# A change to a kernel

A Trainium2 kernel in Tile for eight cores. Each change is traced through the code before it is run; then its result is given, and at the end why.

## The inputs

From the reference program:

~~~python
D_MODEL = 1024
BATCH = 1
SEQ = 2048
DEPTH = 1
HEAD_DIM = D_MODEL // 16
ATTN_HEADS = 6
ATTN_WIDTH = ATTN_HEADS * HEAD_DIM
ATTN_PATTERNS = ((128, 1), (512, 4), (2048, 16))
HEADS_PER_PATTERN = ATTN_HEADS // len(ATTN_PATTERNS)
CONV_GROUPS = 4
CONV_WIDTH = CONV_GROUPS * HEAD_DIM
CONV_TAPS = 31
LRU_HEADS = 6
LRU_WIDTH = LRU_HEADS * HEAD_DIM
LRU_CONV_TAPS = 4
LRU_C = 8.0
MIX_WIDTH = ATTN_WIDTH + CONV_WIDTH + LRU_WIDTH
D_FF = 4 * D_MODEL
RMS_EPS = 1e-6
LN_EPS = 1e-5
Q0 = 0
K0 = Q0 + ATTN_WIDTH
V0 = K0 + ATTN_WIDTH
CA0 = V0 + ATTN_WIDTH
CG0 = CA0 + CONV_WIDTH
LG0 = CG0 + CONV_WIDTH
LX0 = LG0 + LRU_WIDTH
IN_COLS = LX0 + LRU_WIDTH
kernel_name = "hymba_style_conv_dilattn_rglru_block"
_drawn_inputs = setup_float32
def setup_float32(seed: int = 0) -> dict:
    key = jax.random.key(0)
    ks = jax.random.split(key, 20)
    n = jax.random.normal
    f32 = jnp.float32
    x = n(ks[0], (BATCH, SEQ, D_MODEL), f32)
    norm1_g = 1.0 + 0.02 * n(ks[1], (DEPTH, D_MODEL), f32)
    w_in = n(ks[2], (DEPTH, D_MODEL, IN_COLS), f32) * D_MODEL ** -0.5
    conv_dw_w = n(ks[3], (DEPTH, CONV_TAPS, CONV_WIDTH), f32) * CONV_TAPS ** -0.5
    conv_dw_b = 0.02 * n(ks[4], (DEPTH, CONV_WIDTH), f32)
    conv_ln_g = 1.0 + 0.02 * n(ks[5], (DEPTH, CONV_WIDTH), f32)
    conv_ln_b = 0.02 * n(ks[6], (DEPTH, CONV_WIDTH), f32)
    lru_conv_w = n(ks[7], (DEPTH, LRU_CONV_TAPS, LRU_WIDTH), f32) * LRU_CONV_TAPS ** -0.5
    lru_conv_b = 0.02 * n(ks[8], (DEPTH, LRU_WIDTH), f32)
    blk = LRU_WIDTH // LRU_HEADS
    lru_wa = n(ks[9], (DEPTH, LRU_HEADS, blk, blk), f32) * blk ** -0.5
    lru_ba = 0.02 * n(ks[10], (DEPTH, LRU_WIDTH), f32)
    lru_wx = n(ks[11], (DEPTH, LRU_HEADS, blk, blk), f32) * blk ** -0.5
    lru_bx = 0.02 * n(ks[12], (DEPTH, LRU_WIDTH), f32)
    a_c = jax.random.uniform(ks[13], (DEPTH, LRU_WIDTH), f32, 0.9, 0.999)
    a0 = a_c ** (1.0 / LRU_C)
    lru_lambda = jnp.log(a0) - jnp.log1p(-a0)
    w_out = n(ks[14], (DEPTH, MIX_WIDTH, D_MODEL), f32) * MIX_WIDTH ** -0.5
    norm2_g = 1.0 + 0.02 * n(ks[15], (DEPTH, D_MODEL), f32)
    w_up = n(ks[16], (DEPTH, D_MODEL, D_FF), f32) * D_MODEL ** -0.5
    w_down = n(ks[17], (DEPTH, D_FF, D_MODEL), f32) * D_FF ** -0.5
    final_g = 1.0 + 0.02 * n(ks[18], (D_MODEL,), f32)
    return {"x": x, "norm1_g": norm1_g, "w_in": w_in, "conv_dw_w": conv_dw_w, "conv_dw_b": conv_dw_b,
            "conv_ln_g": conv_ln_g, "conv_ln_b": conv_ln_b, "lru_conv_w": lru_conv_w, "lru_conv_b": lru_conv_b,
            "lru_wa": lru_wa, "lru_ba": lru_ba, "lru_wx": lru_wx, "lru_bx": lru_bx, "lru_lambda": lru_lambda,
            "w_out": w_out, "norm2_g": norm2_g, "w_up": w_up, "w_down": w_down, "final_g": final_g}
def setup_float32(seed=0):
    import zlib
    import numpy as np
    out = dict(_drawn_inputs(seed))
    spreads = {}
    factors = {'norm1_g': 5.126,
     'conv_dw_b': 31.836,
     'conv_ln_g': 59.464,
     'conv_ln_b': 64.0,
     'lru_ba': 21.866,
     'lru_bx': 43.41,
     'norm2_g': 10.456,
     'final_g': 25.334,
     'lru_conv_b': 5.156}
    for name, (base, spread) in spreads.items():
        noise = np.random.default_rng([zlib.crc32(name.encode()), seed]).standard_normal(out[name].shape)
        drawn = base * np.exp(spread * noise) if base else spread * noise
        out[name] = __import__('jax').numpy.asarray(drawn.astype(out[name].dtype))
    for name, factor in factors.items():
        out[name] = (out[name] * factor).astype(out[name].dtype)
    return out
def setup_inputs():
    return {k: jnp.asarray(v).astype(jnp.bfloat16) for k, v in setup_float32(0).items()}
~~~

## The kernel

This version passes the check below.

~~~python
import numpy as np
import ml_dtypes
import concourse.bass as bass
import concourse.tile as tile
from concourse import mybir
from concourse.dve_ops import TENSOR_TENSOR_REDUCE_ADD_MIN
from concourse.libnrt import PhysicalAddress, get_dma_mask_from_physical, logical_to_physical_core_id
from concourse.kernels.custom_comms.mesh import (
    tile_mesh_allgather_device,
    tile_mesh_alltoall_device,
)
BF = mybir.dt.bfloat16
F32 = mybir.dt.float32
ACT = mybir.ActivationFunctionType
ALU = mybir.AluOpType
AX = mybir.AxisListType
GROUPS = [list(range(8))]
BIG = 1.0e30
D = 1024
def input_shard_spec():
    return {}
def _tables():
    p = np.arange(128)
    ident = np.eye(128, dtype=np.float32)
    nat = (p % 16) * 8 + p // 16
    perm = np.zeros((128, 128), np.float32)
    perm[p, nat] = 1.0
    def neg(dist, ok):
        return np.where(ok, -dist, -BIG).astype(np.float32)
    kk = np.arange(256)
    d1 = nat[:, None] + 128 - kk[None, :]
    t1 = np.zeros((2, 128, 2, 256), np.float32)
    for later in range(2):
        for a in range(2):
            t1[later, :, a] = neg(d1, (d1 >= 0) & (d1 <= 128) & ((kk >= 128) | (later + a > 0)))
    base = lambda a: 256 * (p % 8) + 128 * a + 8 * (p // 8)
    own = 8 * np.arange(256)
    t3 = np.zeros((128, 2, 256), np.float32)
    t2 = np.zeros((2, 128, 2, 512), np.float32)
    for a in range(2):
        dt = base(a)[:, None] - own[None, :]
        t3[:, a] = neg(dt // 16, (dt >= 0) & (dt % 16 == 0))
        for half in range(2):
            shift = 4 if half == 0 else -4
            d = np.concatenate([dt, dt - shift], axis=1)
            t2[half, :, a] = neg(d // 4, (d >= 0) & (d <= 512))
    flags = np.zeros((8, 128, 10), np.float32)
    for c in range(8):
        flags[c, :, 0] = -BIG if c == 0 else 0.0
        flags[c, :, 1] = 0.0 if c == 0 else 1.0
        if c > 0:
            flags[c, :, 2 + c - 1] = 1.0
    slopes = 2.0 ** (-8.0 * np.arange(1, 7) / 6)
    s = [float(slopes[h] * (1, 4, 16)[h // 2]) for h in range(6)]
    qs = np.zeros((128, 3), np.float32)
    for h in range(6):
        qs[(h % 2) * 64 : (h % 2) * 64 + 64, h // 2] = 0.125 / s[h]
    return ident, perm, t1, t2, t3, flags, s, qs
def kernel(tc, ins, outs):
    nc = tc.nc
    out = outs[0]
    bf = lambda a: np.ascontiguousarray(a).astype(ml_dtypes.bfloat16)
    ident_n, perm_n, t1_n, t2_n, t3_n, flags_n, slope, qs_n = _tables()
    i_ident = nc.inline_tensor(bf(ident_n), "c_ident")
    packed = np.concatenate(
        [perm_n, t3_n.reshape(128, 512)], axis=1
    )
    i_pack = nc.inline_tensor(bf(packed), "c_pack")
    i_id32 = nc.inline_tensor(bf(np.tile(np.eye(32, dtype=np.float32), (4, 1))), "c_idsmall")
    i_t1 = nc.inline_tensor(bf(t1_n), "c_tone")
    i_t2 = nc.inline_tensor(bf(t2_n), "c_ttwo")
    flags_n = np.concatenate([flags_n, np.broadcast_to(qs_n, (8, 128, 3))], axis=2)
    i_flags = nc.inline_tensor(np.ascontiguousarray(flags_n), "c_flags")
    x = ins["x"][0]
    w_in = ins["w_in"][0].rearrange("(k p) c -> p k c", p=128)
    w_out = ins["w_out"][0].rearrange("(k p) c -> p k c", p=128)
    w_up = ins["w_up"][0].rearrange("(k p) f -> p k f", p=128)
    w_down = ins["w_down"][0].rearrange("(f p) d -> p f d", p=128)
    pid = nc.sync.partition_id()
    from contextlib import ExitStack
    es = ExitStack()
    with es:
        P = lambda name, bufs=1, **k: es.enter_context(tc.tile_pool(name=name, bufs=bufs, **k))
        cp = P("const")
        wp = P("weights", 6)
        keep = P("keep")
        sm_ = P("small", 4)
        mes = ExitStack()
        es.callback(mes.close)
        M = lambda name, bufs=1, **k: mes.enter_context(tc.tile_pool(name=name, bufs=bufs, **k))
        xp = M("xraw", 5)
        wk = M("work", 2)
        big = M("big")
        pp = P("psum", 1, space=bass.MemoryType.PSUM)
        BANKS = {"z": 4, "S": 2}
        def bank(dtype=F32, tag="z"):
            return pp.tile([128, 512 if dtype == F32 else 1024], dtype, name=f"bank_{tag}", tag=tag, bufs=BANKS[tag])
        turned = pp.tile([128, 2, 512], BF, name="turned")
        summed = pp.tile([128, 4, 128], F32, name="summed")
        ident = cp.tile([128, 128], BF, name="ident")
        rows1 = cp.tile([11, 128], BF, name="rows1")
        nc.scalar.dma_start(rows1[0:8, :], ins["norm1_g"][0].rearrange("(a b) -> a b", b=128))
        nc.scalar.dma_start(rows1[8:11, :], ins["lru_lambda"][0].rearrange("(a b) -> a b", b=128))
        nc.scalar.dma_start(ident[:], i_ident[:])
        rows2 = cp.tile([76, 128], BF, name="rows2")
        nc.gpsimd.memset(rows2[:], 0.0)
        nc.gpsimd.dma_start(rows2[0:62, :], ins["conv_dw_w"][0].rearrange("k (t b) -> (k t) b", b=128))
        nc.gpsimd.dma_start(rows2[64:76, :], ins["lru_conv_w"][0].rearrange("k (t b) -> (k t) b", b=128))
        id32 = cp.tile([128, 32], BF, name="id32")
        nc.gpsimd.dma_start(id32[:], i_id32[:])
        xs_view = x.rearrange("(a p r) d -> r a p d", a=2, r=8)
        xn_view = x.rearrange("(b p) d -> b p d", p=128)
        def load_x(kind, a, dst=None):
            t = dst if dst is not None else xp.tile([128, D], BF, name="xr")
            if kind == "own":
                nc.sync.dma_start(t[:], xs_view[bass.ds(pid, 1), a][0])
            elif kind == "oth":
                nc.sync.dma_start(t[:], xs_view[bass.ds((pid + 4) % 8, 1), a][0])
            else:
                nc.sync.dma_start(t[:], xn_view[bass.ds((pid * 2 + (15 + a)) % 16, 1)][0])
            return t
        x_keep = [keep.tile([128, D], BF, name=f"xk{a}") for a in range(2)]
        xr_nat = [load_x("nat", 0)]
        xr_nat += [load_x("nat", 1 + a, x_keep[a]) for a in range(2)]
        manual = ExitStack()
        es.callback(manual.close)
        E = mybir.EngineType
        manual.enter_context(tc.manual_schedule(engines={E.PE, E.Activation, E.DVE, E.Pool}))
        ones = cp.tile([128, 128], BF, name="ones")
        nc.vector.memset(ones[:], 1.0 / 256)
        minus = cp.tile([128, 128], BF, name="minus")
        nc.vector.memset(minus[:], -1.0 / 256)
        uc2 = big.tile([128, 2, 292], BF, name="uc2")
        lneps = cp.tile([128, 1], F32, name="lneps")
        nc.vector.memset(lneps[:], 1e-5)
        nhalf = cp.tile([128, 2], F32, name="nhalf")
        nc.vector.memset(nhalf[:], -0.5)
        wab = cp.tile([128, 2, 3, 128], BF, name="wab")
        nc.vector.memset(wab[:], 0.0)
        nc.vector.memset(uc2[:, :, 288:292], 0.0)
        centre = cp.tile([128, 128], BF, name="centre")
        nc.vector.tensor_tensor(centre[:], ident[:], ones[:], ALU.subtract)
        ps = bank(BF)
        nc.tensor.transpose(ps[:, 0:11], rows1[:], ident[0:11, 0:11])
        g1c = cp.tile([128, 11], F32, name="g1c")
        nc.vector.tensor_copy(g1c[:], ps[:, 0:11])
        der = cp.tile([128, 32], F32, name="der")
        hba, hbx, sp, nsp, hlg, hlb = (slice(0, 3), slice(3, 6), slice(6, 9), slice(9, 12), slice(12, 14), slice(14, 16))
        dc = lambda s, i: der[:, s.start + i : s.start + i + 1]
        lam = g1c[:, 8:11]
        tmpc = cp.tile([128, 16], F32, name="tmpc")
        nc.vector.tensor_scalar(tmpc[:, 0:3], lam, -1.0, 0.0, ALU.mult, ALU.max)
        nc.vector.tensor_scalar(tmpc[:, 3:6], lam, 1.0, 0.0, ALU.mult, ALU.max)
        nc.vector.tensor_tensor(tmpc[:, 6:9], tmpc[:, 0:3], tmpc[:, 3:6], ALU.add)
        nc.scalar.activation(tmpc[:, 6:9], tmpc[:, 6:9], ACT.Exp, scale=-1.0)
        ps = bank(BF)
        nc.tensor.transpose(ps[:, 0:76], rows2[:], ident[0:76, 0:76])
        hcw = cp.tile([128, 64], BF, name="hcw")
        nc.vector.tensor_scalar_mul(hcw[:], ps[:, 0:64], 0.5)
        rw = cp.tile([128, 12], BF, name="rw")
        nc.vector.tensor_copy(rw[:], ps[:, 64:76])
        ps = bank()
        for g in range(8):
            taps = hcw[:].rearrange("p (q s t) -> p t s q", q=8, s=4)[:, g // 4]
            for s_ in range(4):
                nc.tensor.matmul(
                    ps[s_ * 32 : s_ * 32 + 32, g * 8 : g * 8 + 8],
                    ident[:, (g % 4) * 32 : (g % 4) * 32 + 32],
                    taps[:, s_, :],
                    start=True,
                    stop=True,
                    tile_position=(0, s_ * 32),
                )
        wc4 = cp.tile([128, 64], BF, name="wc4")
        nc.vector.tensor_copy(wc4[:], ps[:, 0:64])
        dcw = big.tile([128, 64, 32], BF, name="dcw")
        drw = cp.tile([128, 12, 128], BF, name="drw")
        def conv_taps(i):
            sl = slice(i * 16, i * 16 + 16)
            nc.vector.tensor_tensor(
                dcw[:, sl, :],
                id32[:].unsqueeze(1).broadcast_to([128, 16, 32]),
                wc4[:, sl].unsqueeze(2).broadcast_to([128, 16, 32]),
                ALU.mult,
            )
        def lru_taps(i):
            sl = slice(i * 4, i * 4 + 4)
            nc.vector.tensor_tensor(
                drw[:, sl, :],
                ident[:].unsqueeze(1).broadcast_to([128, 4, 128]),
                rw[:, sl].unsqueeze(2).broadcast_to([128, 4, 128]),
                ALU.mult,
            )
        rows = [cp.tile([n, 128], BF, name=f"rows_{n}") for n in (9, 14)]
        cols = cp.tile([128, 24], F32, name="cols")
        col = {}
        starts = (0, 9)
        fold = lambda nm: ins[nm][0].rearrange("(a b) -> a b", b=128)
        params = [
            ("rb", 3, fold("lru_conv_b")),
            ("ba", 3, fold("lru_ba")),
            ("bx", 3, fold("lru_bx")),
            ("cb", 2, fold("conv_dw_b")),
            ("lg", 2, fold("conv_ln_g")),
            ("lb", 2, fold("conv_ln_b")),
            ("g2", 8, fold("norm2_g")),
        ]
        def load_rows(some, part):
            at = 0
            for nm, n, src in some:
                nc.gpsimd.dma_start(rows[part][at : at + n, :], src)
                col[nm] = starts[part] + at
                at += n
        def turn_rows(part):
            n = (9, 14)[part]
            ps = bank(BF)
            nc.tensor.transpose(ps[:, 0:n], rows[part][:], ident[0:n, 0:n])
            nc.vector.tensor_copy(cols[:, starts[part] : starts[part] + n], ps[:, 0:n])
        def halve(s_, nm):
            n = s_.stop - s_.start
            nc.vector.tensor_scalar_mul(der[:, s_], cols[:, col[nm] : col[nm] + n], 0.5)
        load_rows(params[:3], 0)
        C = lambda nm, i=0: cols[:, col[nm] + i : col[nm] + i + 1]
        w_qk = wp.tile([128, 8, 768], BF, name="w_qk", tag="w")
        w_vc = wp.tile([128, 8, 896], BF, name="w_vc", tag="w")
        w_lr = wp.tile([128, 8, 768], BF, name="w_lr", tag="w")
        nc.sync.dma_start(w_lr[:, :, 384:768], w_in[:, :, 2048:2432])
        flags = cp.tile([128, 13], F32, name="flags")
        nc.sync.dma_start(flags[:], i_flags[bass.ds(pid, 1)][0])
        qs = flags[:, 10:13]
        xr_own = [load_x("own", a) for a in range(2)]
        for g, nm in enumerate(("lru_wa", "lru_wx")):
            for e in range(2):
                o = e * 64
                nc.sync.dma_start(
                    wab[o : o + 64, g, :, o : o + 64], ins[nm][0].rearrange("(t e) i o -> e i t o", e=2)[e]
                )
        nc.sync.dma_start(w_qk[:, :, 0:384], w_in[:, :, 0:384])
        nc.sync.dma_start(w_qk[:, :, 384:768], w_in[:, :, 384:768])
        pack = cp.tile([128, 640], BF, name="pack")
        nc.sync.dma_start(pack[:], i_pack[:])
        perm = pack[:, 0:128]
        tb3 = pack[:, 128:640].rearrange("p (a k) -> p a k", a=2)
        nc.sync.dma_start(w_vc[:, :, 0:384], w_in[:, :, 768:1152])
        xr_oth = [load_x("oth", a) for a in range(2)]
        nc.sync.dma_start(w_vc[:, :, 384:896], w_in[:, :, 1152:1664])
        tb2 = cp.tile([128, 2, 512], BF, name="tb2")
        nc.sync.dma_start(tb2[:], i_t2[bass.ds(pid // 4, 1)][0])
        tb1 = cp.tile([128, 2, 256], BF, name="tb1")
        nc.sync.dma_start(tb1[:], i_t1[bass.ds((pid + 7) // 8, 1)][0])
        nc.sync.dma_start(w_lr[:, :, 0:384], w_in[:, :, 1664:2048])
        w_o = wp.tile([128, 8, D], BF, name="w_o", tag="w")
        nc.sync.dma_start(w_o[:], w_out)
        w_u = []
        for j in range(4):
            t = wp.tile([128, 8, 1024], BF, name=f"w_u{j}", tag="w")
            nc.sync.dma_start(t[:], w_up[:, :, j * 1024 : (j + 1) * 1024])
            w_u.append(t)
        gf = cp.tile([128, D], BF, name="gf")
        nc.sync.dma_start(gf[:], ins["final_g"][:].partition_broadcast(128))
        xT = big.tile([128, 8, 896], BF, name="xT")
        def rstd_of(ssq, eps=1e-6):
            v = sm_.tile([128, 1], F32, name="msq")
            r = sm_.tile([128, 1], F32, name="rstd")
            nc.gpsimd.tensor_scalar(v[:], ssq, 1.0 / D, eps, ALU.mult, ALU.add)
            nc.gpsimd.tensor_tensor(r[:], v[:], nhalf[:, 0:1], ALU.pow)
            return r
        def norm_of(xr):
            junk = wk.tile([128, D], BF, name="junk", bufs=1)
            ssq = sm_.tile([128, 1], F32, name="ssq")
            nc.scalar.activation(junk[:], xr[:], ACT.Square, accum_out=ssq[:])
            return xr, rstd_of(ssq[:])
        def scaled(xr, r):
            xn = wk.tile([128, D], BF, name="xn", bufs=4)
            nc.vector.tensor_scalar_mul(xn[:], xr[:], r[:])
            return xn
        def flip(xn):
            ps = bank(BF)
            for k in range(8):
                nc.tensor.transpose(ps[:, k * 128 : (k + 1) * 128], xn[:, k * 128 : (k + 1) * 128], ident[:])
            return ps
        def settle(ps, c0):
            nc.vector.tensor_tensor(
                xT[:, :, c0 : c0 + 128],
                ps[:].rearrange("p (k t) -> p k t", k=8),
                g1c[:, 0:8].unsqueeze(2).broadcast_to([128, 8, 128]),
                ALU.mult,
            )
        def zT(w, c0, x0, n):
            ps = bank()
            for k in range(8):
                nc.tensor.matmul(ps[:, 0:n], w[:, k, c0 : c0 + 128], xT[:, k, x0 : x0 + n], start=k == 0, stop=k == 7)
            return ps
        def ztok(w, c0, n, x0):
            ps = bank()
            for k in range(8):
                nc.tensor.matmul(ps[:, 0:n], xT[:, k, x0 : x0 + 128], w[:, k, c0 : c0 + n], start=k == 0, stop=k == 7)
            return ps
        qT = [big.tile([128, 256], BF, name=f"qT{g}") for g in range(3)]
        kT = [big.tile([128, n], BF, name=f"kT{g}") for g, n in ((0, 384), (1, 512), (2, 256))]
        v_own = [big.tile([128, 256], BF, name=f"vo{a}") for a in range(2)]
        v_oth = [big.tile([128, 128], BF, name=f"vx{a}") for a in range(2)]
        v_nat = [big.tile([128, 128], BF, name=f"vn{a}") for a in range(3)]
        def make_q(g):
            ps = zT(w_qk, g * 128, 0 if g else 640, 256)
            if g:
                o_, i_ = qT[g][:].rearrange("p (a m s) -> p s a m", a=2, s=8), ps[:, 0:256].rearrange("p (s a m) -> p s a m", s=8, a=2)
            else:
                o_, i_ = qT[0][:].rearrange("p (a r m) -> p a m r", a=2, r=8), ps[:, 0:256].rearrange("p (a m r) -> p a m r", a=2, r=8)
            nc.scalar.activation(o_, i_, ACT.Identity, scale=qs[:, g : g + 1])
        def make_k(g, x0, n, o=0):
            ps = zT(w_qk, 384 + g * 128, x0, n)
            nc.scalar.copy(kT[g][:, o : o + n], ps[:, 0:n])
        def make_v(dst, c0, n, x0):
            ps = ztok(w_vc, c0, n, x0)
            nc.scalar.copy(dst[:], ps[:, 0:n])
        Y1 = big.tile([128, 2, 68], F32, name="Y1")
        Y23 = big.tile([128, 2, 2, 68], F32, name="Y23")
        Yr = big.tile([128, 2, 2, 68], F32, name="Yr")
        class Unit:
            n_out = 0
            def __init__(self, g, a, h, keys, vals, tb, Y):
                self.n = len(U)
                self.g, self.a, self.h, self.keys, self.vals, self.tb, self.Y = g, a, h, keys, vals, tb, Y
                self.W, self.lo = len(vals) * 128, h * 64
            def scores(self):
                g, W, h, lo, Y = self.g, self.W, self.h, self.lo, self.Y
                S = bank(tag="S")
                nc.tensor.matmul(
                    S[:, 0:W],
                    qT[g][lo : lo + 64, self.a * 128 : (self.a + 1) * 128],
                    kT[g][lo : lo + 64, self.keys : self.keys + W],
                    start=True,
                    stop=True,
                )
                nc.vector.custom_op(
                    TENSOR_TENSOR_REDUCE_ADD_MIN,
                    out=S[:, 0:W],
                    in0=S[:, 0:W],
                    in1=self.tb,
                    s0=3.0e38,
                    s1=-slope[2 * g + h],
                    accum_out=Y[:, 66 + h : 67 + h],
                )
                self.pr = wk.tile([128, 512], BF, name="pr", bufs=3)
                nc.scalar.activation(
                    self.pr[:, 0:W],
                    S[:, 0:W],
                    ACT.Exp,
                    scale=-1.0,
                    bias=Y[:, 66 + h : 67 + h],
                    accum_out=Y[:, 64 + h : 65 + h],
                )
            def turn(self):
                pt = turned[:, self.n % 2, :]
                for b in range(self.W // 128):
                    nc.tensor.transpose(pt[:, b * 128 : (b + 1) * 128], self.pr[:, b * 128 : (b + 1) * 128], ident[:])
                self.pT = wk.tile([128, 512], BF, name="pT", bufs=3)
                nc.vector.tensor_copy(self.pT[:, 0 : self.W], pt[:, 0 : self.W])
            def values(self):
                if self.h == 0:
                    Unit.n_out += 1
                O, lo, vals = summed[:, Unit.n_out % 4, :], self.lo, self.vals
                for b, v in enumerate(vals):
                    nc.tensor.matmul(
                        O[:, lo : lo + 64],
                        self.pT[:, b * 128 : (b + 1) * 128],
                        v[:, lo : lo + 64],
                        start=b == 0,
                        stop=b == len(vals) - 1,
                    )
                if self.h == 1:
                    nc.scalar.copy(self.Y[:, 0:64].bitcast(BF), O[:, 0:128])
        U = []
        for a in range(2):
            for h in range(2):
                U.append(Unit(2, a, h, 0, [v_own[0][:, 128:256], v_own[1][:, 128:256]], tb3[:, a, :], Y23[:, a, 1, :]))
        for a in range(2):
            for h in range(2):
                vals = [v_own[0][:, 0:128], v_own[1][:, 0:128], v_oth[0][:], v_oth[1][:]]
                U.append(Unit(1, a, h, 0, vals, tb2[:, a, :], Y23[:, a, 0, :]))
        for a in range(2):
            for h in range(2):
                U.append(Unit(0, a, h, a * 128, [v_nat[a][:], v_nat[a + 1][:]], tb1[:, a, :], Y1[:, a, :]))
        def step(i):
            if i >= 3:
                U[i - 3].values()
            if 2 <= i <= len(U) + 1:
                U[i - 2].turn()
            if i < len(U):
                U[i].scores()
        mixT = keep.tile([128, 8, 256], BF, name="mixT")
        xr = big.tile([128, 3, 260], BF, name="xrl")
        u = big.tile([128, 3, 256], BF, name="ul")
        av = big.tile([128, 3, 256], F32, name="av")
        bv = big.tile([128, 3, 256], F32, name="bv")
        gg = big.tile([128, 3, 256], BF, name="gg")
        carry = big.tile([128, 6], F32, name="carry")
        every = big.tile([128, 8, 6], F32, name="every")
        sumr = big.tile([128, 3], F32, name="sumr")
        q2 = big.tile([128, 3, 256], F32, name="q2")
        hh = q2
        wv = big.tile([128, 3, 256], BF, name="wv")
        def lru_in(t):
            ps = zT(w_lr, 384 + t * 128, 636, 260)
            nc.scalar.copy(xr[:, t, :], ps[:, 0:260])
            nc.vector.tensor_scalar(xr[:, t, 0:4], xr[:, t, 0:4], flags[:, 1:2], None, ALU.mult)
        def lru_conv(t):
            ps = bank()
            for k in range(4):
                nc.tensor.matmul(ps[:, 0:256], drw[:, k * 3 + t, :], xr[:, t, 1 + k : 257 + k], start=k == 0, stop=k == 3)
            nc.scalar.activation(u[:, t, :], ps[:, 0:256], ACT.Identity, bias=C("rb", t))
        def lru_gates(t):
            ps = bank()
            for g in range(2):
                nc.tensor.matmul(ps[:, g * 256 : (g + 1) * 256], wab[:, g, t, :], u[:, t, :], start=True, stop=True)
            th = wk.tile([128, 2, 256], F32, name="th")
            nc.scalar.activation(th[:, 0, :], ps[:, 0:256], ACT.Tanh, scale=0.5, bias=dc(hba, t), accum_out=sumr[:, t : t + 1])
            nc.scalar.activation(av[:, t, :], th[:, 0, :], ACT.Exp, scale=dc(nsp, t), bias=dc(nsp, t))
            ty = wk.tile([128, 256], F32, name="ty", tag="f1", bufs=4)
            nc.scalar.activation(ty[:], th[:, 0, :], ACT.Tanh, scale=dc(sp, t), bias=dc(sp, t))
            nc.scalar.activation(th[:, 1, :], ps[:, 256:512], ACT.Tanh, scale=0.5, bias=dc(hbx, t))
            a2 = wk.tile([128, 256], F32, name="a2", tag="f1", bufs=4)
            nc.scalar.activation(a2[:], av[:, t, :], ACT.Square)
            nc.vector.scalar_tensor_tensor(q2[:, t, :], a2[:], 1.0, ty[:], ALU.add, ALU.mult)
            nc.vector.scalar_tensor_tensor(wv[:, t, :], th[:, 1, :], 1.0, u[:, t, :], ALU.add, ALU.mult)
        ge, gz = {}, {}
        def gate_in(t):
            ps = gz[t] = zT(w_lr, t * 128, 640, 256)
            ge[t] = wk.tile([128, 256], F32, name="ge", bufs=3)
            nc.scalar.activation(ge[t][:], ps[:, 0:256], ACT.Square)
            nc.vector.tensor_scalar(ge[t][:], ge[t][:], 0.044715, 1.0, ALU.mult, ALU.add)
            nc.vector.tensor_tensor(ge[t][:], ge[t][:], ps[:, 0:256], ALU.mult)
            nc.scalar.activation(ge[t][:], ge[t][:], ACT.Tanh, scale=0.7978845608028654)
        def gate_out(t):
            nc.vector.scalar_tensor_tensor(gg[:, t, :], ge[t][:], 1.0, gz[t][:, 0:256], ALU.add, ALU.mult)
        ucv = big.tile([128, 2, 256], BF, name="ucv")
        usq = big.tile([128, 2, 256], BF, name="usq")
        u4 = big.tile([128, 4, 2, 288], BF, name="u4")
        def glu(t):
            pg = zT(w_vc, 640 + t * 128, 608, 288)
            th = wk.tile([128, 288], F32, name="thc", bufs=1)
            nc.scalar.activation(th[:], pg[:, 0:288], ACT.Tanh, scale=0.5)
            pa = zT(w_vc, 384 + t * 128, 608, 288)
            nc.vector.scalar_tensor_tensor(uc2[:, t, 0:288], th[:], 1.0, pa[:, 0:288], ALU.add, ALU.mult)
            nc.vector.tensor_scalar(uc2[:, t, 0:32], uc2[:, t, 0:32], flags[:, 1:2], None, ALU.mult)
        def lru_local(t):
            nc.vector.tensor_tensor(bv[:, t, :], q2[:, t, :], wv[:, t, :], ALU.mult)
            nc.vector.tensor_tensor_scan(hh[:, t, :], av[:, t, :], bv[:, t, :], 0.0, ALU.mult, ALU.add)
            nc.vector.tensor_copy(carry[:, 3 + t : 4 + t], hh[:, t, 255:256])
        def spread(t):
            for g in range(4):
                ps = bank()
                for s_ in range(4):
                    nc.tensor.matmul(
                        ps[s_ * 32 : s_ * 32 + 32, 0:288],
                        ident[:, g * 32 : g * 32 + 32],
                        uc2[:, t, s_ : 288 + s_],
                        start=True,
                        stop=True,
                        tile_position=(0, s_ * 32),
                    )
                if g % 2:
                    nc.scalar.copy(u4[:, g, t, :], ps[:, 0:288])
                else:
                    nc.vector.tensor_copy(u4[:, g, t, :], ps[:, 0:288])
        def depthwise(t):
            ps = bank()
            for q in range(8):
                for g in range(4):
                    nc.tensor.matmul(
                        ps[g * 32 : g * 32 + 32, 0:256],
                        dcw[:, (t * 4 + g) * 8 + q, :],
                        u4[:, g, t, 2 + 4 * q : 258 + 4 * q],
                        start=q == 0,
                        stop=q == 7,
                        tile_position=(0, g * 32),
                    )
            nc.scalar.activation(ucv[:, t, :], ps[:, 0:256], ACT.Identity, bias=C("cb", t))
        HALVES = [(a, h) for a in range(2) for h in range(2)]
        def project(part, acc, halves=HALVES):
            for a, h in halves:
                if (a, h) not in acc:
                    acc[a, h] = bank(tag="SSzz"[a * 2 + h])
                for k in part:
                    nc.tensor.matmul(
                        acc[a, h][:],
                        mixT[:, k, a * 128 : (a + 1) * 128],
                        w_o[:, k, h * 512 : (h + 1) * 512],
                        start=k == 3,
                        stop=k == 2,
                    )
        def weigh():
            nm = big.tile([128, 2, 3, 2], F32, name="nm")
            lw = big.tile([128, 2, 3, 2], F32, name="lw")
            nc.vector.tensor_copy(nm[:, :, 0, :], Y1[:, :, 66:68])
            nc.vector.tensor_copy(lw[:, :, 0, :], Y1[:, :, 64:66])
            nc.vector.tensor_copy(nm[:, :, 1:3, :], Yr[:, :, :, 66:68])
            nc.vector.tensor_copy(lw[:, :, 1:3, :], Yr[:, :, :, 64:66])
            mn = big.tile([128, 2, 2], F32, name="mn")
            nc.vector.tensor_reduce(mn[:], nm[:].rearrange("p a g h -> p a h g"), axis=AX.X, op=ALU.min)
            nc.vector.tensor_tensor(nm[:], mn[:].unsqueeze(2).broadcast_to([128, 2, 3, 2]), nm[:], ALU.subtract)
            nc.scalar.activation(nm[:], nm[:], ACT.Exp)
            return nm, mn, lw
        def gather_heads(nm, mn, lw):
            nc.vector.tensor_tensor(lw[:], lw[:], nm[:], ALU.mult)
            nc.vector.reduce_sum(mn[:], lw[:].rearrange("p a g h -> p a h g"), axis=AX.X)
            nc.vector.reciprocal(mn[:], mn[:])
            nc.vector.tensor_tensor(nm[:], nm[:], mn[:].unsqueeze(2).broadcast_to([128, 2, 3, 2]), ALU.mult)
            ya = big.tile([128, 2, 3, 128], BF, name="ya")
            for a in range(2):
                for g in range(3):
                    src = (Y1[:, a, 0:64] if g == 0 else Yr[:, a, g - 1, 0:64]).bitcast(BF)
                    nc.vector.tensor_tensor(
                        ya[:, a, g, :].rearrange("p (h d) -> p h d", h=2),
                        src.rearrange("p (h d) -> p h d", h=2),
                        nm[:, a, g, :].unsqueeze(2).broadcast_to([128, 2, 64]),
                        ALU.mult,
                    )
                ps = bank(BF)
                for g in range(3):
                    nc.tensor.transpose(ps[:, g * 128 : (g + 1) * 128], ya[:, a, g, :], perm)
                nc.scalar.copy(mixT[:, 0:3, a * 128 : (a + 1) * 128], ps[:, 0:384].rearrange("p (g t) -> p g t", g=3))
        nn = [norm_of(t) for t in xr_nat]
        nc.scalar.activation(tmpc[:, 9:12], tmpc[:, 6:9], ACT.Ln, bias=1.0)
        nc.scalar.activation(tmpc[:, 12:15], tmpc[:, 9:12], ACT.Exp)
        no = [norm_of(t) for t in xr_own]
        load_rows(params[3:], 1)
        fl = [flip(scaled(*nn[0])), flip(scaled(*nn[1]))]
        settle(fl[0], 512)
        fl.append(flip(scaled(*nn[2])))
        settle(fl[1], 640)
        settle(fl[2], 768)
        lru_taps(0)
        fl = [flip(scaled(*n)) for n in no]
        lru_taps(1)
        lru_taps(2)
        nc.vector.tensor_tensor(tmpc[:, 0:3], tmpc[:, 0:3], tmpc[:, 9:12], ALU.add)
        nc.vector.tensor_scalar_mul(der[:, sp], tmpc[:, 0:3], 4.0)
        nc.vector.tensor_scalar_mul(der[:, nsp], tmpc[:, 0:3], -4.0)
        lru_in(0)
        for a in range(2):
            settle(fl[a], a * 128)
        conv_taps(0)
        conv_taps(1)
        conv_taps(2)
        conv_taps(3)
        manual.close()
        manual.enter_context(tc.manual_schedule(engines={E.Pool}))
        lru_in(1)
        lru_in(2)
        turn_rows(0)
        halve(hba, "ba")
        halve(hbx, "bx")
        for t in range(3):
            lru_conv(t)
        make_q(2)
        lru_gates(0)
        make_k(2, 0, 256)
        lru_gates(1)
        make_q(1)
        lru_gates(2)
        make_k(1, 0, 256)
        sm = sm_.tile([128, 3], F32, name="sm")
        nc.vector.tensor_scalar(sm[:], sumr[:], 256.0, None, ALU.add)
        nc.vector.tensor_tensor(sm[:], sm[:], der[:, nsp], ALU.mult)
        nc.scalar.activation(carry[:, 0:3], sm[:], ACT.Exp)
        nc.scalar.activation(q2[:], q2[:], ACT.Sqrt, scale=0.25)
        no = [norm_of(t) for t in xr_oth]
        make_v(v_own[0], 128, 256, 0)
        make_v(v_own[1], 128, 256, 128)
        step(0)
        lru_local(0)
        glu(0)
        turn_rows(1)
        g2b = cols[:, col["g2"] : col["g2"] + 8]
        halve(hlg, "lg")
        halve(hlb, "lb")
        step(1)
        lru_local(1)
        xn = [scaled(*n) for n in no]
        glu(1)
        step(2)
        lru_local(2)
        tile_mesh_allgather_device(tc, every[:], carry[:], "R p f -> S p R f", replica_groups=GROUPS, stream="lru")
        fl = [flip(t) for t in xn]
        step(3)
        for a in range(2):
            settle(fl[a], 256 + a * 128)
        spread(0)
        make_k(1, 256, 256, 256)
        spread(1)
        step(4)
        make_v(v_oth[0], 128, 128, 256)
        make_v(v_oth[1], 128, 128, 384)
        depthwise(0)
        step(5)
        make_q(0)
        depthwise(1)
        step(6)
        make_k(0, 512, 384)
        ce = [bank() for t in range(2)]
        for t in range(2):
            for s_ in range(2):
                nc.tensor.matmul(ce[t][:, 0:256], (centre if s_ == t else minus)[:], ucv[:, s_, :], start=s_ == 0, stop=s_ == 1)
        for t in range(2):
            nc.scalar.activation(usq[:, t, :], ce[t][:, 0:256], ACT.Square)
        step(7)
        psq = bank()
        for t in range(2):
            nc.tensor.matmul(psq[:, 0:256], ones[:], usq[:, t, :], start=t == 0, stop=t == 1)
        var = wk.tile([128, 256], F32, name="var", tag="f1", bufs=4)
        nc.scalar.activation(var[:], psq[:, 0:256], ACT.Sqrt, bias=lneps[:])
        step(8)
        rs = wk.tile([128, 256], F32, name="rs", tag="f1", bufs=4)
        nc.vector.reciprocal(rs[:], var[:])
        e, th = [], []
        for t in range(2):
            e.append(wk.tile([128, 256], F32, name="lne", tag="f1", bufs=4))
            nc.vector.tensor_tensor(e[t][:], ce[t][:, 0:256], rs[:], ALU.mult)
            th.append(wk.tile([128, 256], F32, name="thl", tag="f1", bufs=4))
            nc.scalar.activation(th[t][:], e[t][:], ACT.Tanh, scale=dc(hlg, t), bias=dc(hlb, t))
        for a in range(3):
            make_v(v_nat[a], 0, 128, 512 + a * 128)
        step(9)
        for t in range(2):
            nc.vector.tensor_scalar(e[t][:], e[t][:], dc(hlg, t), dc(hlb, t), ALU.mult, ALU.add)
            nc.vector.scalar_tensor_tensor(mixT[:, 3 + t, :], th[t][:], 1.0, e[t][:], ALU.add, ALU.mult)
        step(10)
        tile_mesh_alltoall_device(
            tc,
            Yr[:].rearrange("p a g f -> p (a g f)"),
            Y23[:].rearrange("p a g f -> p (a g f)"),
            "R (m S) f -> S (R m) f",
            replica_groups=GROUPS,
        )
        gate_in(0)
        step(11)
        gate_in(1)
        step(12)
        gate_out(0)
        gate_in(2)
        hs = big.tile([128, 8], F32, name="hs")
        hin = big.tile([128, 3], F32, name="hin")
        def resume(t):
            nc.vector.tensor_tensor_scan(hs[:], every[:, :, t], every[:, :, 3 + t], 0.0, ALU.mult, ALU.add)
            sel = sm_.tile([128, 8], F32, name="sel")
            nc.vector.tensor_tensor(sel[:], hs[:], flags[:, 2:10], ALU.mult)
            nc.vector.reduce_sum(hin[:, t : t + 1], sel[:], axis=AX.X)
            nc.vector.tensor_tensor_scan(hh[:, t, :], av[:, t, :], bv[:, t, :], hin[:, t : t + 1], ALU.mult, ALU.add)
            nc.vector.scalar_tensor_tensor(mixT[:, 5 + t, :], hh[:, t, :], 0.5, gg[:, t, :], ALU.mult, ALU.mult)
        gate_out(1)
        step(13)
        resume(0)
        gate_out(2)
        step(14)
        resume(1)
        nm, mn, lw = weigh()
        resume(2)
        acc = {}
        project((3, 4), acc)
        project((5, 6, 7), acc)
        gather_heads(nm, mn, lw)
        w_d = []
        for j in range(4):
            t = wp.tile([128, 8, D], BF, name=f"w_d{j}", tag="w")
            nc.sync.dma_start(t[:], w_down[:, j * 8 : (j + 1) * 8, :])
            w_d.append(t)
        mes.close()
        fp = P("ffn", reuse_waits="tile")
        f2p = P("ffn2", 2, reuse_waits="tile")
        x2 = [fp.tile([128, D], F32, name=f"x2{a}") for a in range(2)]
        x2T = fp.tile([128, 8, 256], BF, name="x2T")
        rsq = fp.tile([128, 2], F32, name="rsq")
        xb = {}
        def residual(a, h):
            sl = slice(h * 512, (h + 1) * 512)
            nc.vector.tensor_tensor(x2[a][:, sl], acc[a, h][:], x_keep[a][:, sl], ALU.add)
            xb[a, h] = f2p.tile([128, 512], BF, name="xb")
            nc.scalar.copy(xb[a, h][:], x2[a][:, sl])
        def refold(a, h):
            pt = bank(BF)
            for k in range(4):
                nc.tensor.transpose(pt[:, k * 128 : (k + 1) * 128], xb[a, h][:, k * 128 : (k + 1) * 128], ident[:])
            nc.vector.tensor_tensor(
                x2T[:, h * 4 : h * 4 + 4, a * 128 : (a + 1) * 128],
                pt[:, 0:512].rearrange("p (k t) -> p k t", k=4),
                g2b[:, h * 4 : h * 4 + 4].unsqueeze(2).broadcast_to([128, 4, 128]),
                ALU.mult,
            )
        prev = None
        for a in range(2):
            for h in range(2):
                project((0, 1, 2), acc, [(a, h)])
                residual(a, h)
                if prev:
                    refold(*prev)
                prev = (a, h)
        refold(*prev)
        for a in range(2):
            junk = f2p.tile([128, D], BF, name="junk")
            ssq = sm_.tile([128, 1], F32, name="ssq")
            nc.scalar.activation(junk[:], x2[a][:], ACT.Square, accum_out=ssq[:])
            nc.vector.tensor_scalar(ssq[:], ssq[:], 1.0 / D, 1e-6, ALU.mult, ALU.add)
            nc.vector.reciprocal(rsq[:, a : a + 1], ssq[:])
        manual.close()
        ffT = fp.tile([128, 32, 256], BF, name="ffT")
        for f2 in range(16):
            ps = bank(tag="z")
            for s_ in range(2):
                f = f2 * 2 + s_
                for k in range(8):
                    nc.tensor.matmul(
                        ps[:, s_ * 256 : (s_ + 1) * 256],
                        w_u[f // 8][:, k, (f % 8) * 128 : (f % 8 + 1) * 128],
                        x2T[:, k, :],
                        start=k == 0,
                        stop=k == 7,
                    )
            rl = f2p.tile([128, 512], BF, name="rl")
            nc.scalar.activation(rl[:], ps[:], ACT.Relu)
            nc.vector.tensor_tensor(ffT[:, f2 * 2 : f2 * 2 + 2, :].rearrange("p f t -> p (f t)"), rl[:], rl[:], ALU.mult)
        outv = out[0].rearrange("(r a p) d -> a p r d", a=2, p=128)
        def down(a, h, f, po):
            nc.tensor.matmul(
                po[:],
                ffT[:, f, a * 128 : (a + 1) * 128],
                w_d[f // 8][:, f % 8, h * 512 : (h + 1) * 512],
                start=f == 0,
                stop=f == 31,
            )
        rec = [fp.tile([128, 8, D], BF, name=f"rec{a}") for a in range(2)]
        nc.gpsimd.memset(rec[1][:], 0.0)
        po = [bank() for _ in range(2)]
        for f in range(32):
            for h in range(2):
                down(0, h, f, po[h])
        ss = sm_.tile([128, 2], F32, name="ss2")
        junk = f2p.tile([128, D], BF, name="junk")
        for h in range(2):
            sl = slice(h * 512, (h + 1) * 512)
            nc.vector.scalar_tensor_tensor(x2[0][:, sl], po[h][:], rsq[:, 0:1], x2[0][:, sl], ALU.mult, ALU.add)
            nc.scalar.activation(junk[:, sl], x2[0][:, sl], ACT.Square, accum_out=ss[:, h : h + 1])
        ssq = sm_.tile([128, 1], F32, name="ssq")
        nc.vector.tensor_tensor(ssq[:], ss[:, 0:1], ss[:, 1:2], ALU.add)
        r = rstd_of(ssq[:])
        yo = f2p.tile([128, D], BF, name="yo")
        nc.vector.scalar_tensor_tensor(yo[:], x2[0][:], r[:], gf[:], ALU.mult, ALU.mult)
        tile_mesh_allgather_device(tc, rec[0][:], yo[:], "R p f -> S p R f", replica_groups=GROUPS)
        nc.sync.dma_start(outv[0], rec[0][:])
        ss = sm_.tile([128, 2], F32, name="ss2")
        xg = fp.tile([128, D], F32, name="xg")
        yl = fp.tile([128, D], BF, name="yl")
        pre = fp.tile([128, 1], F32, name="pre")
        junk = f2p.tile([128, D], BF, name="junk")
        po = [bank(tag="S") for _ in range(2)]
        for h in range(2):
            sl = slice(h * 512, (h + 1) * 512)
            for f in range(32):
                down(1, h, f, po[h])
            nc.vector.scalar_tensor_tensor(x2[1][:, sl], po[h][:], rsq[:, 1:2], x2[1][:, sl], ALU.mult, ALU.add)
            nc.scalar.activation(junk[:, sl], x2[1][:, sl], ACT.Square, accum_out=ss[:, h : h + 1])
            if h == 0:
                nc.vector.tensor_scalar(pre[:], ss[:, 0:1], 1.0 / D, 1e-6, ALU.mult, ALU.add)
            nc.vector.tensor_tensor(xg[:, sl], x2[1][:, sl], gf[:, sl], ALU.mult)
        rt = fp.tile([128, 1], F32, name="rt")
        nc.scalar.activation(rt[:], ss[:, 1:2], ACT.Sqrt, scale=1.0 / D, bias=pre[:])
        r = fp.tile([128, 1], F32, name="rfin")
        nc.vector.reciprocal(r[:], rt[:])
        nc.scalar.mul(yl[:, 0:512], xg[:, 0:512], r[:])
        nc.vector.tensor_scalar_mul(yl[:, 512:1024], xg[:, 512:1024], r[:])
        with tc.collective(replica_groups=GROUPS, shared_outs=[rec[1][:]], sems=1, stream="last") as cc:
            (got,) = cc.sems
            for arm in tc.SwitchCoreId([E.Pool], n=128):
                rank = arm.logical % 8
                me = int(arm) % 128
                base = arm.logical - rank
                to = PhysicalAddress.from_phys(logical_to_physical_core_id(base))
                if rank:
                    cc.remote_dma(
                        rec[1][:, rank, :],
                        yl[:],
                        remote_sem=got,
                        pid=to.pnc,
                        routing_id=to.rid,
                        dma_engine_mask=get_dma_mask_from_physical(me, to.phys),
                    )
                else:
                    cc.wait_entry_barrier(synchronizes=[rec[1][:]])
                    total = sum(
                        get_dma_mask_from_physical(logical_to_physical_core_id(base + k), me).bit_count()
                        for k in range(1, 8)
                    )
                    cc.wait_inc(got, total, acquire=[rec[1][:]])
        nc.scalar.dma_start(outv[1][:, 0:1, :], yl[:].unsqueeze(1))
        nc.sync.dma_start(outv[1][:, 1:8, :], rec[1][:, 1:8, :])
~~~

## The check

Each version is built for the chip and then run in the instruction-level simulator with its race detector on. The run must end, and the outputs must be finite and agree with the reference within bounds. A version can fail by a data race, a semaphore race, a deadlock, NaN or inf, wrong values, a read of memory that it has not written, or a refusal by the build. The simulator fills memory that was never written with NaN and refuses most reads of bytes that still belong to an earlier tile. Tile gives a tile its slot at its first write; tiles of one tag take their slots in the order in which the code first writes them, while other ready work may be reordered; a deadlock over slots is found when the kernel is built.

## Change 1, to the kernel above

~~~diff
--- before.py
+++ after.py
@@ -729,8 +729,35 @@
                 start=f == 0,
                 stop=f == 31,
             )
-        rec = [fp.tile([128, 8, D], BF, name=f"rec{a}") for a in range(2)]
-        nc.gpsimd.memset(rec[1][:], 0.0)
+        def rank0(arm):
+            base = arm.logical - arm.logical % 8
+            return PhysicalAddress.from_phys(logical_to_physical_core_id(base))
+        def arrivals(arm, ranks):
+            base = arm.logical - arm.logical % 8
+            return sum(
+                get_dma_mask_from_physical(logical_to_physical_core_id(base + k), int(arm) % 128).bit_count()
+                for k in ranks
+            )
+        def push(cc, arm, dst, src, sem):
+            to = rank0(arm)
+            cc.remote_dma(
+                dst,
+                src,
+                remote_sem=sem,
+                pid=to.pnc,
+                routing_id=to.rid,
+                dma_engine_mask=get_dma_mask_from_physical(int(arm) % 128, to.phys),
+            )
+        NEAR, FAR = range(1, 4), range(4, 8)
+        rec = fp.tile([128, 8, D], BF, name="rec")
+        W = D // 2 + 1
+        recn = fp.tile([128, 4, W], F32, name="recn")
+        recf = fp.tile([128, 4, W], F32, name="recf")
+        slot = lambda k: (recn if k < 4 else recf)[:, k % 4, :]
+        for t in (rec, recn, recf):
+            nc.gpsimd.memset(t[:], 0.0)
+        warm = fp.tile([128, 1], F32, name="warm")
+        nc.scalar.activation(warm[:], lneps[:], ACT.Sqrt)
         po = [bank() for _ in range(2)]
         for f in range(32):
             for h in range(2):
@@ -744,53 +771,62 @@
         ssq = sm_.tile([128, 1], F32, name="ssq")
         nc.vector.tensor_tensor(ssq[:], ss[:, 0:1], ss[:, 1:2], ALU.add)
         r = rstd_of(ssq[:])
-        yo = f2p.tile([128, D], BF, name="yo")
+        yo = fp.tile([128, D], BF, name="yo")
         nc.vector.scalar_tensor_tensor(yo[:], x2[0][:], r[:], gf[:], ALU.mult, ALU.mult)
-        tile_mesh_allgather_device(tc, rec[0][:], yo[:], "R p f -> S p R f", replica_groups=GROUPS)
-        nc.sync.dma_start(outv[0], rec[0][:])
-        ss = sm_.tile([128, 2], F32, name="ss2")
-        xg = fp.tile([128, D], F32, name="xg")
-        yl = fp.tile([128, D], BF, name="yl")
-        pre = fp.tile([128, 1], F32, name="pre")
-        junk = f2p.tile([128, D], BF, name="junk")
-        po = [bank(tag="S") for _ in range(2)]
-        for h in range(2):
-            sl = slice(h * 512, (h + 1) * 512)
-            for f in range(32):
-                down(1, h, f, po[h])
-            nc.vector.scalar_tensor_tensor(x2[1][:, sl], po[h][:], rsq[:, 1:2], x2[1][:, sl], ALU.mult, ALU.add)
-            nc.scalar.activation(junk[:, sl], x2[1][:, sl], ACT.Square, accum_out=ss[:, h : h + 1])
-            if h == 0:
-                nc.vector.tensor_scalar(pre[:], ss[:, 0:1], 1.0 / D, 1e-6, ALU.mult, ALU.add)
-            nc.vector.tensor_tensor(xg[:, sl], x2[1][:, sl], gf[:, sl], ALU.mult)
-        rt = fp.tile([128, 1], F32, name="rt")
-        nc.scalar.activation(rt[:], ss[:, 1:2], ACT.Sqrt, scale=1.0 / D, bias=pre[:])
-        r = fp.tile([128, 1], F32, name="rfin")
-        nc.vector.reciprocal(r[:], rt[:])
-        nc.scalar.mul(yl[:, 0:512], xg[:, 0:512], r[:])
-        nc.vector.tensor_scalar_mul(yl[:, 512:1024], xg[:, 512:1024], r[:])
-        with tc.collective(replica_groups=GROUPS, shared_outs=[rec[1][:]], sems=1, stream="last") as cc:
-            (got,) = cc.sems
+        with tc.collective(replica_groups=GROUPS, shared_outs=[rec[:]], sems=1, stream="first") as cc:
             for arm in tc.SwitchCoreId([E.Pool], n=128):
                 rank = arm.logical % 8
-                me = int(arm) % 128
-                base = arm.logical - rank
-                to = PhysicalAddress.from_phys(logical_to_physical_core_id(base))
                 if rank:
-                    cc.remote_dma(
-                        rec[1][:, rank, :],
-                        yl[:],
-                        remote_sem=got,
-                        pid=to.pnc,
-                        routing_id=to.rid,
-                        dma_engine_mask=get_dma_mask_from_physical(me, to.phys),
-                    )
+                    push(cc, arm, rec[:, rank, :], yo[:], cc.sems[0])
                 else:
-                    cc.wait_entry_barrier(synchronizes=[rec[1][:]])
-                    total = sum(
-                        get_dma_mask_from_physical(logical_to_physical_core_id(base + k), me).bit_count()
-                        for k in range(1, 8)
-                    )
-                    cc.wait_inc(got, total, acquire=[rec[1][:]])
-        nc.scalar.dma_start(outv[1][:, 0:1, :], yl[:].unsqueeze(1))
-        nc.sync.dma_start(outv[1][:, 1:8, :], rec[1][:, 1:8, :])
+                    cc.wait_entry_barrier(synchronizes=[rec[:]])
+                    cc.wait_inc(cc.sems[0], arrivals(arm, range(1, 8)), acquire=[rec[:]])
+        nc.sync.dma_start(outv[0][:, 0:1, :], yo[:].unsqueeze(1))
+        nc.sync.dma_start(outv[0][:, 1:8, :], rec[:, 1:8, :])
+        ss = fp.tile([128, 3], F32, name="ss3")
+        xl = fp.tile([128, W], F32, name="xl")
+        xlb = xl[:, 0 : W - 1].bitcast(BF)
+        pre = fp.tile([128, 1], F32, name="pre")
+        rt = fp.tile([128, 1], F32, name="rt")
+        junk = f2p.tile([128, D], BF, name="junk")
+        cuts = (0, 512, 768, 1024)
+        for i in range(3):
+            sl = slice(cuts[i], cuts[i + 1])
+            n = cuts[i + 1] - cuts[i]
+            po = bank(tag="z" if i == 1 else "S")
+            for f in range(32):
+                nc.tensor.matmul(
+                    po[:, 0:n],
+                    ffT[:, f, 128:256],
+                    w_d[f // 8][:, f % 8, sl],
+                    start=f == 0,
+                    stop=f == 31,
+                )
+            nc.vector.scalar_tensor_tensor(x2[1][:, sl], po[:, 0:n], rsq[:, 1:2], x2[1][:, sl], ALU.mult, ALU.add)
+            nc.scalar.activation(junk[:, sl], x2[1][:, sl], ACT.Square, accum_out=ss[:, i : i + 1])
+            nc.vector.tensor_tensor(xlb[:, sl], x2[1][:, sl], gf[:, sl], ALU.mult)
+            if i == 1:
+                nc.vector.tensor_tensor(pre[:], ss[:, 0:1], ss[:, 1:2], ALU.add)
+                nc.vector.tensor_scalar(pre[:], pre[:], 1.0 / D, 1e-6, ALU.mult, ALU.add)
+        nc.scalar.activation(rt[:], ss[:, 2:3], ACT.Sqrt, scale=1.0 / D, bias=pre[:])
+        nc.vector.reciprocal(xl[:, W - 1 : W], rt[:])
+        with tc.collective(replica_groups=GROUPS, shared_outs=[recn[:], recf[:]], sems=3, stream="last") as cc:
+            early, near, far = cc.sems
+            for arm in tc.SwitchCoreId([E.Pool], n=128):
+                rank = arm.logical % 8
+                if rank:
+                    for i in range(3):
+                        sl = slice(cuts[i] // 2, cuts[i + 1] // 2 if i < 2 else W)
+                        push(cc, arm, slot(rank)[:, sl], xl[:, sl], early if i < 2 else near if rank in NEAR else far)
+                else:
+                    cc.wait_entry_barrier(synchronizes=[recn[:], recf[:]])
+                    cc.wait_inc(early, 2 * arrivals(arm, range(1, 8)), acquire=[recn[:], recf[:]])
+                    cc.wait_inc(near, arrivals(arm, NEAR), acquire=[recn[:]])
+                    cc.wait_inc(far, arrivals(arm, FAR), acquire=[recf[:]])
+        yl = fp.tile([128, 8, D], BF, name="yl")
+        for k in range(8):
+            src = slot(k) if k else xl[:]
+            nc.vector.tensor_scalar_mul(yl[:, k, :], src[:, 0 : W - 1].bitcast(BF), src[:, W - 1 : W])
+            if k in (0, 3, 7):
+                lo = {0: 0, 3: 1, 7: 4}[k]
+                nc.sync.dma_start(outv[1][:, lo : k + 1, :], yl[:, lo : k + 1, :])
~~~

### Trace

1. Hunks in order.
 - Helpers `rank0`, `arrivals` and `push` are added. `rank0` and `arrivals` touch no memory.
 - `rec` becomes one [128,8,1024] BF tile. New are `recn`, `recf` [128,4,513] F32 and `warm`. All three receive buffers get a Pool memset.
 - `yo` moves to `fp`. The allgather becomes a collective "first" with one semaphore, and two DMAs write `outv[0]`.
 - The second half is cut at (0,512,768,1024), with banks S, z, S. `xl` [128,513] F32 holds bf16 data in columns 0..511 and 1/rms in 512.
 - Collective "last" has three semaphores and three pushes per sender. Then `yl` [128,8,1024] is scaled and stored by three DMAs.

2. Space, since the tail grows. `fp` with 32-byte rounding: x2 8192, x2T 4096, rsq 32, ffT 16384, rec 16384, recn and recf 16448, warm 32, yo 2048, ss3 32, xl 2080, pre and rt 64, yl 16384. That is 82176. `f2p`: xb 2048, junk 4096, rl 2048, so 8192. Total 90368 bytes.
 The pools freed by `mes.close()` held: xp 10240; work 28800 (junk 2048, xn 8192, pr 3072, pT 3072, th 4096, f1 4096, ge 3072, thc 1152); big about 52400 (xT 14336, u4 4608, dcw 4096, av, bv and q2 9216, and the rest). That is about 91400. The other pools are common to both phases, so the tail stays under a peak that already fits, by about 1 KiB. The absolute total also fits: wp 98304, keep 8192, const near 14000 and small under 1000 give about 212000 at most, against the usable about 208 KiB the Trainium skill gives per partition. The const figure is rounded up: 256×8 for eight [128]-wide BF tiles, wab 1536, drw 3072, pack 1280, tb2 2048, tb1 1024, gf 2048 and about 750 of small tiles make 11800, so the tail is nearer 209500.

3. Does anything read unwritten bytes? In `rec`, rank 0 reads slots 1..7, each pushed whole by one sender. Slot 0 is memset and unread, and `outv[0][:, 0:1]` comes from `yo`. On other cores slots 1..7 are the memset zeros. In `recn`, slot(1..3) is indices 1..3; in `recf`, slot(4..7) is indices 0..3. `recn` index 0 is only memset.

4. Push slices: i=0 gives 0:256, i=1 gives 256:384, i=2 gives 384:513. They cover 0..512 exactly, scale column included. The writes through `xlb[:, sl]` are BF 0:512, 512:768, 768:1024, which is F32 columns 0:256, 256:384, 384:512. The reciprocal writes column 512. Every pushed byte has a writer ahead of it in the code, in the same tile.

5. Semaphore "first": each of seven ranks makes one push. The old code counted mask bits per push for k in 1..7, and `arrivals(arm, range(1, 8))` is the same sum with the same mask direction (sender to receiver). It is a full-count wait.

6. Semaphore "last": could increments of different pushes meet one wait early? `early` gets i=0 and i=1 from seven senders, and `2 * arrivals(arm, range(1, 8))` is that complete total; no partial wait on it exists. `near` gets only i=2 of ranks 1..3 against `arrivals(arm, NEAR)`, `far` only i=2 of ranks 4..7 against FAR. The Trainium skill warns that two DMAs sharing a semaphore make an intermediate value meaningless; here only the sum of everything is awaited.

7. Is there a race when `early` acquires `recn` while i=2 pushes still land there? The reader of slot(1) comes after `cc.wait_inc(near, ..., acquire=[recn[:]])`, and slot(4) after the `far` wait on `recf`. Both waits follow the `early` wait in one Pool stream, so a reader behind near or far is behind early too. The three pushes of one sender target disjoint columns.

8. Can a push land before rank 0's memset? `shared_outs=[recn[:], recf[:]]` names both buffers, and that of "first" names `rec`. The internals of the barrier are not printed; its form is that of the passing collective, with more buffers and semaphores.

9. Deadlock: rank 0's Pool waits in "first" for seven `yo`, which depend only on each sender's first half. It then waits in "last" for pushes that follow the senders' second half. In these two collectives no sender waits on data from rank 0. Memsets and `rstd_of`, also on Pool, precede both in code.

10. PSUM: `bank("S")` at i=0 and i=2 uses the two S slots last held by `acc`, whose reader `residual` is done; i=1 takes one z bank. Widths 512, 256, 256 fit one bank, and each group opens with `start=f == 0`.

11. Arithmetic: at i=1 `pre` = (ss0+ss1)/D + 1e-6; then rt = sqrt(ss2/D + pre), and its reciprocal lies in column 512. `yl[:, k]` = bf16(x2·gf) × that scalar. The change adds one bf16 rounding, about 0.4% at worst, to a bf16 output. The first two squares enter before `pre` is read.

12. Operands: the F32 [128,1] pointer scalar and the BF input share a start partition, and DVE computes in fp32. The remote DMAs go F32 to F32, so no cast. `warm` is Sqrt of 1e-5, finite. On other cores zeros times zero stay finite.

13. Stores: k=0 sends 0:1, k=3 sends 1:4, k=7 sends 4:8. Each follows its own multiplies and the ranges are disjoint. Other cores now write zeros to `outv[0]` slots 1..7 as well; the passing version already leaves `outv[1]` that way off rank 0, so only rank 0's output can be what is compared.

14. Weighing: no fault was found. The riskiest new access is DVE's read of `recn`/`recf` while pushes on three semaphores arrive; the `early`, `near` and `far` waits with their acquires close it. What remains open is how the collective treats several semaphores and two acquires of one buffer, and the thin space margin. The forecast is a pass.

Verdict before the run: it passes the check (chance of passing: 77 in 100).

### Result

The version passed the check.

## Why change 1 passed

A near version produced NaN or inf:

~~~text
concourse.bass_interp.WorkerFailure: Worker process crashed during simulation: 8 (exit code 1)
Worker 8 raised bass_rust.NonfiniteError: xl_1807 has 1 nan elements, 0.0030281007751937986%
~~~

From that version to this one:

~~~diff
--- before.py
+++ after.py
@@ -751,7 +751,7 @@
         NEAR, FAR = range(1, 4), range(4, 8)
         rec = fp.tile([128, 8, D], BF, name="rec")
-        W = D + 2
-        recn = fp.tile([128, 4, W], BF, name="recn")
-        recf = fp.tile([128, 4, W], BF, name="recf")
+        W = D // 2 + 1
+        recn = fp.tile([128, 4, W], F32, name="recn")
+        recf = fp.tile([128, 4, W], F32, name="recf")
         slot = lambda k: (recn if k < 4 else recf)[:, k % 4, :]
         for t in (rec, recn, recf):
@@ -785,5 +785,6 @@
         nc.sync.dma_start(outv[0][:, 1:8, :], rec[:, 1:8, :])
         ss = fp.tile([128, 3], F32, name="ss3")
-        xl = fp.tile([128, W], BF, name="xl")
+        xl = fp.tile([128, W], F32, name="xl")
+        xlb = xl[:, 0 : W - 1].bitcast(BF)
         pre = fp.tile([128, 1], F32, name="pre")
         rt = fp.tile([128, 1], F32, name="rt")
@@ -804,10 +805,10 @@
             nc.vector.scalar_tensor_tensor(x2[1][:, sl], po[:, 0:n], rsq[:, 1:2], x2[1][:, sl], ALU.mult, ALU.add)
             nc.scalar.activation(junk[:, sl], x2[1][:, sl], ACT.Square, accum_out=ss[:, i : i + 1])
-            nc.vector.tensor_tensor(xl[:, sl], x2[1][:, sl], gf[:, sl], ALU.mult)
+            nc.vector.tensor_tensor(xlb[:, sl], x2[1][:, sl], gf[:, sl], ALU.mult)
             if i == 1:
                 nc.vector.tensor_tensor(pre[:], ss[:, 0:1], ss[:, 1:2], ALU.add)
                 nc.vector.tensor_scalar(pre[:], pre[:], 1.0 / D, 1e-6, ALU.mult, ALU.add)
         nc.scalar.activation(rt[:], ss[:, 2:3], ACT.Sqrt, scale=1.0 / D, bias=pre[:])
-        nc.vector.reciprocal(xl[:, D:W].bitcast(F32), rt[:])
+        nc.vector.reciprocal(xl[:, W - 1 : W], rt[:])
         with tc.collective(replica_groups=GROUPS, shared_outs=[recn[:], recf[:]], sems=3, stream="last") as cc:
             early, near, far = cc.sems
@@ -816,5 +817,5 @@
                 if rank:
                     for i in range(3):
-                        sl = slice(cuts[i], cuts[i + 1] if i < 2 else W)
+                        sl = slice(cuts[i] // 2, cuts[i + 1] // 2 if i < 2 else W)
                         push(cc, arm, slot(rank)[:, sl], xl[:, sl], early if i < 2 else near if rank in NEAR else far)
                 else:
@@ -826,5 +827,5 @@
         for k in range(8):
             src = slot(k) if k else xl[:]
-            nc.vector.tensor_scalar_mul(yl[:, k, :], src[:, 0:D], src[:, D:W].bitcast(F32))
+            nc.vector.tensor_scalar_mul(yl[:, k, :], src[:, 0 : W - 1].bitcast(BF), src[:, W - 1 : W])
             if k in (0, 3, 7):
                 lo = {0: 0, 3: 1, 7: 4}[k]
~~~

The easiest place to break was the float32 factor that travels in the same row as bf16 data.

The near version kept `xl` in BF with `W = D + 2`, put the reciprocal in `xl[:, D:W].bitcast(F32)`, and pushed `768:1026` as bf16 for i=2. That slice is 258 wide, and 1 of 128 × 258 = 33024 elements is 0.0030281%, the printed percentage. The message names `xl` but no instruction; of the reads of `xl` only this push has that count (the other two pushes read 65536 and 32768 elements). The low 16 bits of a good float32 factor can look like a bf16 NaN (exponent all ones, mantissa not zero). No arithmetic went wrong, only the view.

Here `xl = fp.tile([128, W], F32, name="xl")` makes the push read float32. Column 512 is read as the float32 it is. Columns 0 to 511 each hold two bf16 values; the upper one gives sign, exponent and top mantissa, so finite bf16 data reads as finite float32. Products are written and read through bf16 bitcasts of those columns only.

The deciding rule, that a value is tested for NaN in the dtype of the access, comes from the message and the differing lines. Equal dtypes mean no cast, so on a chip the near push should move the same bytes (not run).

The trace in hindsight. No step decided it: step 12 has "F32 to F32, so no cast" but never asks whether bf16 pairs read as finite float32. Its "The remote DMAs go F32 to F32" is also false for the collective "first", which pushes the bf16 `yo` into the bf16 `rec`; the dtypes are equal there too, so no cast arises.

Step 2 is false: "make 11800". Its own items give 13056 + 750 = 13806, so "nearer 209500" falls too; the tail is about 211500, still under about 208 KiB.

Step 7 is false: "Both waits follow the `early` wait in one Pool stream". Here `cc.wait_inc` executes nothing; `recn` and `recf` each stand in two acquire lists, so their readers await both counts.

Step 9 is false: "rank 0's Pool waits". Here `cc.wait_inc` does not hold Pool; the readers wait.

Step 8 and step 13's "only rank 0's output" rest on unprinted code. The pass settles step 14's doubts on semaphores and space for this build.

To carry over. When a change packs a float32 value into a row of bf16 data, check in which dtype each transfer reads those bytes: a bf16 view of a float32 low half can show NaN, while a float32 view of two finite bf16 values is finite.
